# A change to a kernel

A Trainium2 kernel in raw Bass. Each change is traced through the code before it is run; then its result is given, and at the end why.

## The inputs

From the reference program:

~~~python
D_MODEL = 1024
BATCH = 1
SEQ = 1024
DEPTH = 1
GRID_W = 64
CONV_W = 512
CONV_K = 3
N_HEADS = 8
HEAD_DIM = 64
ATTN_W = N_HEADS * HEAD_DIM
WIN_R = 8
WIN_C = 16
Q_ROWS = 8
Q_COLS = 16
K_COLS = 32
N_CBLK = GRID_W // Q_COLS
NEG_INF = -1e30
N_BRANCH = 2
PROJ_W = 3 * CONV_W + 3 * ATTN_W + N_BRANCH * D_MODEL
N_EXPERTS = 32
TOP_K = 4
D_EXPERT = D_MODEL
SWIGLU_ALPHA = 1.702
SWIGLU_LIMIT = 7.0
MOE_BLOCK = 128
NORM_EPS = 1e-6
kernel_name = "hybrid_shortconv_natten_moe_block"
_drawn_inputs = setup_inputs
def setup_inputs(seed: int = 0) -> dict:
    key = jax.random.key(seed)
    ks = jax.random.split(key, 20)
    f32 = jnp.float32
    nrm = lambda k, shape, scale: jax.random.normal(k, shape, f32) * scale
    L, D, E, F = DEPTH, D_MODEL, N_EXPERTS, D_EXPERT
    return {
        'x': nrm(ks[0], (BATCH, SEQ, D), 1.0),
        'norm_mix': 1.0 + nrm(ks[1], (L, D), 0.01),
        'w_in': nrm(ks[2], (L, D, PROJ_W), D ** -0.5),
        'conv_w': nrm(ks[3], (L, CONV_K, CONV_W), CONV_K ** -0.5),
        'w_out_conv': nrm(ks[4], (L, CONV_W, D), CONV_W ** -0.5),
        'q_norm': 1.0 + nrm(ks[5], (L, HEAD_DIM), 0.01),
        'k_norm': 1.0 + nrm(ks[6], (L, HEAD_DIM), 0.01),
        'rpb': nrm(ks[7], (L, N_HEADS, 2 * WIN_R - 1, 2 * WIN_C - 1), 0.02),
        'w_out_attn': nrm(ks[8], (L, ATTN_W, D), ATTN_W ** -0.5),
        'w_o': nrm(ks[9], (L, D, D), D ** -0.5),
        'norm_ffn': 1.0 + nrm(ks[10], (L, D), 0.01),
        'w_router': nrm(ks[11], (L, D, E), D ** -0.5),
        'b_router': nrm(ks[12], (L, E), 0.01),
        'w_gate': nrm(ks[13], (L, E, D, F), D ** -0.5),
        'b_gate': nrm(ks[14], (L, E, F), 0.01),
        'w_up': nrm(ks[15], (L, E, D, F), D ** -0.5),
        'b_up': nrm(ks[16], (L, E, F), 0.01),
        'w_down': nrm(ks[17], (L, E, F, D), F ** -0.5),
        'b_down': nrm(ks[18], (L, E, D), 0.01),
    }
def setup_inputs(seed=0):
    import zlib
    import numpy as np
    out = dict(_drawn_inputs(seed))
    spreads = {}
    factors = {'q_norm': 7.264,
     'k_norm': 8.0,
     'rpb': 17.458,
     'b_gate': 8.0,
     'b_up': 21.606,
     'b_down': 8.0}
    for name, (base, spread) in spreads.items():
        noise = np.random.default_rng([zlib.crc32(name.encode()), seed]).standard_normal(out[name].shape)
        drawn = base * np.exp(spread * noise) if base else spread * noise
        out[name] = __import__('jax').numpy.asarray(drawn.astype(out[name].dtype))
    for name, factor in factors.items():
        out[name] = (out[name] * factor).astype(out[name].dtype)
    return out
~~~

## The kernel

This version passes the check below. Parts that the changes do not touch are left out, as marked.

~~~python
from contextlib import ExitStack
import numpy as np
import concourse.bass as bass
from concourse import mybir
F32 = mybir.dt.float32
F32R = mybir.dt.float32r
BF16 = mybir.dt.bfloat16
I32 = mybir.dt.int32
U32 = mybir.dt.uint32
ALU = mybir.AluOpType
ACT = mybir.ActivationFunctionType
AX = mybir.AxisListType
P = 128
D = 1024
S = 1024
KT = D // P
# ... lines 17 to 19 left out
GRID_W, ROWS = 64, S // 64
WIN_R, WIN_C = 8, 16
QR, QC = 8, 16
# ... lines 23 to 28 left out
E, TOPK = 32, 4
# ... lines 30 to 44 left out
QD = 256
QT = 32
# ... lines 47 to 83 left out
def build(nc, A, out):
    ctx = ExitStack()
    with ctx:
        def sem(name):
            return ctx.enter_context(nc.semaphore(name))
        def sb(name, shape, dt=F32, where=ctx):
            return where.enter_context(nc.sbuf_tensor(name, shape, dt))
        psum = ctx.enter_context(nc.psum_tensor("psum", [P, 8 * 512], F32))
        bank = [psum[:, 512 * i:512 * i + 512] for i in range(8)]
        h2_rows = nc.dram_tensor("h2_rows", [ROWS_OUT, D], F32).ap()
        bias_parts = nc.dram_tensor("bias_parts", [3, 3, E, D], BF16).ap()
# ... lines 95 to 101 left out
        ones_bf = sb("ones_bf", [P, P], BF16)
# ... lines 103 to 149 left out
        bias_in = vb[:, 0, 0:2, :].rearrange("p a n -> p (a n)")[:, 0:3 * QD]
        bias_rest = vb[:, 1, 0:2, :].rearrange("p a n -> p (a n)")[:, 0:3 * QD]
        bias_bf = [vb[:, 2 + i // 2, 2 * (i % 2), :].bitcast(BF16)[:, 0:3 * QD] for i in range(3)]
# ... lines 153 to 169 left out
        sb("hT_place", [P, KT, S], where=front)
        lo_v = sb("lo_v", [P, 4, S], F32R, where=front)
        tiles_vk = sb("tiles_vk", [P, 2, 2, S], F32R, where=front)
        sb("vb_place", [P, KT, S], where=front)
        hi_vq = sb("hi_vq", [P, 4, S], F32R, where=front)
        tiles_q = sb("tiles_q", [P, 2, 2, S], F32R, where=front)
        hi_k = sb("hi_k", [P, 4, S], F32R, where=front)
        front.close()
        gates = ExitStack()
        h_parts = sb("h_parts", [P, KT, S], F32R, where=gates)
        mixed_hi = sb("mixed_hi", [P, KT, S], F32R, where=gates)
        vb_parts = sb("vb_parts", [P, KT, S], F32R, where=gates)
        yo_parts = sb("yo_parts", [P, KT, S], F32R, where=gates)
        gate_hi = sb("gate_hi", [P, 2, 2 * D], F32R, where=gates)
        merge_hi = sb("merge_hi", [P, D], F32R, where=gates)
        gates.close()
        route = ExitStack()
        sb("h2T_junk_place", [P, 4, S], where=route)
        topi_f = sb("topi_f", [P, TT, TOPK], where=route)
        oh = sb("oh", [P, TT, TOPK, E], where=route)
        negmax = sb("negmax", [P, TT], where=route)
        ev = sb("ev", [P, TT, TOPK], where=route)
        esum = sb("esum", [P, TT], where=route)
        einv = sb("einv", [P, TT], where=route)
        gk = sb("gk", [P, 2, TOPK], where=route)
        ohg = sb("ohg", [P, 2, TOPK, E], where=route)
        gsm = sb("gsm", [P, 2, 2, E], where=route)
        routed_bf = sb("routed_bf", [P, TT, E], BF16, where=route)
        rt = sb("rt", [P, TT, E], where=route)
        rt2 = sb("rt2", [P, TT, E], where=route)
        pos = sb("pos", [P, TT, E], where=route)
        count = sb("count", [P, E], where=route)
        npass = sb("npass", [P, E], where=route)
        scan = sb("scan", [P, 2, 16 + E], where=route)
        pexc = sb("pexc", [P, E], where=route)
        pass_e = sb("pass_e", [P, 4, E], where=route)
        pass_c = sb("pass_c", [P, 8], where=route)
        route.close()
        moe = ExitStack()
        xg = sb("xg", [P, D], where=moe)
        xgb = sb("xgb", [P, QD], where=moe)
        aT_hi = sb("aT_hi", [P, KT, P], F32R, where=moe)
        aT_lo = sb("aT_lo", [P, KT, P], F32R, where=moe)
        aTb = sb("aTb", [P, 2, P], where=moe)
        xTb = sb("xTb", [P, 2, P], where=moe)
        gtb = sb("gtb", [P, QD], where=moe)
        gt = sb("gt", [P, D], where=moe)
        ut = sb("ut", [P, D], where=moe)
        st = sb("st", [P, D], where=moe)
        xT_hi = sb("xT_hi", [P, KT, P], F32R, where=moe)
        xT_lo = sb("xT_lo", [P, KT, P], F32R, where=moe)
        utb = sb("utb", [P, QD], where=moe)
# ... lines 222 to 229 stand in the diff
        islot = sb("islot", [P, 12], where=moe)
        itmp = sb("itmp", [P, 4, 2], where=moe)
        gsum = sb("gsum", [P, 2], where=moe)
        idx_new = sb("idx_new", [P, 2], U32, where=moe)
        idx_cur = sb("idx_cur", [P, 2], U32, where=moe)
        gate_cur = sb("gate_cur", [P, 2], where=moe)
        rows_new = sb("rows_new", [P, 4], where=moe)
        rows_next = sb("rows_next", [P, 4], where=moe)
        rows_cur = sb("rows_cur", [P, 4], where=moe)
        warm = sb("warm", [P, 1], where=moe)
        w_hi = sb("w_hi", [P, SPLIT, CH], F32R, where=moe)
        w_lo = sb("w_lo", [P, SPLIT, CH], F32R, where=moe)
        moe.close()
        def front_tile(n):
            place = tiles_vk if n < 2 * TT else tiles_q
            return [place[:, n % 2, i, :].rearrange("p (k t) -> p k t", k=KT) for i in range(2)]
        def front_hi(it):
            return (hi_vq, hi_k, hi_vq)[it // 2][:, 2 * (it % 2):2 * (it % 2) + 2, :].rearrange("p a n -> p (a n)")
        def front_lo(it):
            return lo_v[:, 2 * it:2 * it + 2, :].rearrange("p a n -> p (a n)") if it < 2 else ring_lo[:, it % MSLOT, :]
        h_hi = [vb_parts[:, :, HALF[0]], h_parts[:, :, HALF[0]]]
        h_lo = [h_parts[:, :, HALF[0]], h_parts[:, :, HALF[1]]]
        yo_hi = [mixed_hi[:, :, HALF[1]], vb_parts[:, :, HALF[0]]]
        yo_lo = [yo_parts[:, :, HALF[0]], yo_parts[:, :, HALF[1]]]
        mixed_lo = [vb_parts[:, :, HALF[1]], yo_parts[:, :, HALF[0]]]
        wo_hi_late = vb_parts[:, :, HALF[0]]
        consts_in = sem("consts_in"); masks_in = sem("masks_in")
        tile_hi = sem("tile_hi"); tile_lo = sem("tile_lo"); front_hi_ok = sem("front_hi_ok"); front_lo_ok = sem("front_lo_ok")
        made = sem("made")
        pool_c = sem("pool_c")
        zero_out = sem("zero_out")
        x_in = [sem(f"x_in{i}") for i in range(2)]
        w_in = [sem(f"w_in{i}") for i in range(MSLOT)]
        xsq = sem("xsq"); xvar = sem("xvar"); xrs = sem("xrs"); xnorm = sem("xnorm")
        xtr = sem("xtr"); xev = sem("xev")
        proj = sem("proj")
        qsq = sem("qsq"); qred = sem("qred"); qvar = sem("qvar"); qrs = sem("qrs"); qnorm = sem("qnorm"); qtr = sem("qtr"); qev = sem("qev")
        gain_ok = sem("gain_ok"); gain_in = sem("gain_in")
        vev = sem("vev"); v_moved = sem("v_moved")
        win_in = sem("win_in"); bias_ok = sem("bias_ok")
        sc = sem("sc"); smin = sem("smin"); sexp = sem("sexp"); sinv = sem("sinv"); snorm = sem("snorm")
        ptr = sem("ptr"); pev = sem("pev"); pvd = sem("pvd"); oev = sem("oev")
        uev = sem("uev"); cmul = sem("cmul"); cconv = sem("cconv"); bmul = sem("bmul")
        mtile = sem("mtile"); msig = sem("msig"); h_hi_ok = sem("h_hi_ok"); h_lo_ok = sem("h_lo_ok"); gate_hi_ok = sem("gate_hi_ok"); gate_lo_ok = sem("gate_lo_ok"); mmul = sem("mmul"); madd = sem("madd"); mhi = sem("mhi"); mixd = sem("mixd")
        yo_hi_ok = sem("yo_hi_ok"); yo_lo_ok = sem("yo_lo_ok"); merge_hi_ok = sem("merge_hi_ok"); merge_lo_ok = sem("merge_lo_ok"); wo_hi_ok = sem("wo_hi_ok"); wo_lo_ok = sem("wo_lo_ok")
        e_mm = sem("e_mm"); xe_in = [sem(f"xe_in{i}") for i in range(2)]; e_x1 = sem("e_x1"); e_sq = sem("e_sq"); e_var = sem("e_var"); e_rs = sem("e_rs")
        e_xn = sem("e_xn"); e_tr = sem("e_tr"); e_ht = sem("e_ht"); e_lg = sem("e_lg"); e_lc = sem("e_lc"); e_mx = sem("e_mx"); e_ix = sem("e_ix")
        x1_out = [sem(f"x1_out{i}") for i in range(2)]; h2_out = [sem(f"h2_out{i}") for i in range(2)]
        f_dve = sem("f_dve"); f_nm = sem("f_nm"); f_exp = sem("f_exp"); f_pe = sem("f_pe"); f_bf = sem("f_bf"); f_gate = sem("f_gate"); f_slot = sem("f_slot"); f_col = sem("f_col"); f_row = sem("f_row"); table_ok = sem("table_ok"); f_first = sem("f_first"); f_num = sem("f_num")
        bias_ld = sem("bias_ld"); bias_dv = sem("bias_dv"); bias_st = sem("bias_st"); rows_ok = sem("rows_ok")
        g_w = [sem(f"g_w{i}") for i in range(NSLOT)]
        g_warm = sem("g_warm"); g_hi = sem("g_hi"); g_lo = sem("g_lo"); g_chunk = sem("g_chunk")
        g_bgu = sem("g_bgu"); g_bd = sem("g_bd")
        g_gu = sem("g_gu"); g_ev = sem("g_ev"); g_sig = sem("g_sig"); g_mul = sem("g_mul"); g_act = sem("g_act")
        g_atr = sem("g_atr"); g_ahi = sem("g_ahi"); g_alo = sem("g_alo"); g_d = sem("g_d"); g_y = sem("g_y")
# ... lines 285 to 303 left out
        for k2 in range(4):
            items.append([(wo[:, 2 * k2:2 * k2 + 2, :], 0, 2, D)])
# ... lines 306 to 338 left out
        def hold(e, s, value):
            e.wait_ge(s, value)
            e.sem_inc(held, 1)
        block = ctx.enter_context(nc.Block())
        @block.sync
        def _(e):
            e.dma_start(xt[0], A["x"][0:P, :]).then_inc(x_in[0], 16)
            e.dma_start(xt[1], A["x"][P:2 * P, :]).then_inc(x_in[1], 16)
            for dst, src in ((nmix[:, :], A["nmix"]), (convw[:, :], A["convw"]),
                             (gain[:, :], A["qkgain"]), (br_b[:, :], A["b_r"].to_broadcast([P, E])), (nffnc[:, :], A["nffnc"]),
                             (wr[:, :, :], A["w_r"].rearrange("(k p) n -> p k n", p=P))):
                e.dma_start(dst, src).then_inc(consts_in, 16)
# ... lines 351 to 357 left out
            for j, b in enumerate(("b_gate", "b_up", "b_down")):
                e.dma_start(bias_in[:, QD * j:QD * j + QD], A[b].rearrange("e (s n) -> (e s) n", s=4)).then_inc(bias_ld, 16)
# ... lines 360 to 365 left out
            for dst in (out, h2_rows):
                for r in (S, S + P):
                    e.dma_start(dst[r:r + P, :], zeros).then_inc(zero_out, 16)
            e.wait_ge(bias_dv, 5)
            for i in range(3):
                for j in range(3):
                    e.dma_start(bias_parts[j, i, :, :].rearrange("e (s n) -> (e s) n", s=4), bias_bf[i][:, QD * j:QD * j + QD]).then_inc(bias_st, 16)
            for n in range(4, 6):
                load_item(n)
            e.wait_ge(vev, TT)
            e.wait_ge(bias_st, 144)
            e.wait_ge(zero_out, 64)
            e.wait_ge(made, 9)
            for cb in range(4):
                for i in range(4):
                    p0 = 64 * (i % 2) + COL_BASE[cb]
                    e.dma_start(vb[32 * i:32 * i + 32, cb, :, :], vnat[p0:p0 + 32, i // 2:TT:2, :]).then_inc(v_moved, 16)
            e.wait_ge(proj, 2 * TT)
            e.dma_start(masks[:, :, :], A["masks"].rearrange("p (v n) -> p v n", v=6)).then_inc(masks_in, 16)
            for n in range(6, 10):
                load_item(n)
            for n in range(10, NI):
                load_item(n)
            wg = A["w_gate"].rearrange("e (k p) n -> p e k n", p=P)
            wu = A["w_up"].rearrange("e (k p) n -> p e k n", p=P)
            wd = A["w_down"].rearrange("e (k p) n -> p e k n", p=P)
            def load_gate_up(p, c0, k, ex):
                _, slot, _, _ = chunk_at(p, c0)
                for j, w in enumerate((wg, wu)):
                    src = w[:, bass.ds(ex, 1), k:k + 1, :].rearrange("p e k n -> p (e k n)")
                    e.dma_start(ring[:, slot, D * j:D * j + D], src).then_inc(g_w[slot], 16)
            for t in range(TT):
                if t == 0:
                    e.wait_ge(oev, pairs)
                    e.wait_ge(mixd, 16)
                    e.dma_start(gain_row, A["nffn"].to_broadcast([P, D])).then_inc(gain_in, 16)
                    e.dma_start(xe[0], A["x"][0:P, :]).then_inc(xe_in[0], 16)
                    e.dma_start(xe[1], A["x"][P:2 * P, :]).then_inc(xe_in[1], 16)
                e.wait_ge(e_x1, 2 * t + 2)
                e.dma_start(out[P * t:P * t + P, :], xe[t % 2]).then_inc(x1_out[t % 2], 16)
                if t == TT - 1:
                    e.wait_ge(e_mm, 2 * TT)
                    for k in range(2):
                        load_gate_up(0, k, k, 0)
                e.wait_ge(e_xn, t + 1)
                e.dma_start(h2_rows[P * t:P * t + P, :], xn[t % 2]).then_inc(h2_out[t % 2], 16)
                if t + 2 < TT:
                    e.wait_ge(x1_out[t % 2], 16 * (t // 2 + 1))
                    e.wait_ge(e_tr, t + 1)
                    e.dma_start(xe[t % 2], A["x"][P * (t + 2):P * (t + 3), :]).then_inc(xe_in[t % 2], 16)
            def load_down(p, c0, c, ex):
                _, slot, _, _ = chunk_at(p, c0)
                for j in range(2):
# ... lines 419 to 428 stand in the diff
            for k in range(2, MSLOT):
                load_gate_up(0, k, k, 0)
            load_bias_gu(0)
            e.wait_ge(x1_out[0], 16 * TT // 2)
            e.wait_ge(x1_out[1], 16 * TT // 2)
            e.wait_ge(h2_out[0], 16 * TT // 2)
            e.wait_ge(h2_out[1], 16 * TT // 2)
            e.wait_ge(e_tr, TT)
            e.wait_ge(g_gat, 16)
            e.wait_ge(g_gatb, 16)
            for k in range(MSLOT, NSLOT):
                load_gate_up(0, k, k, 0)
            e.wait_ge(table_ok, 1)
            n_loop = e.value_load(table[0:1, 2 * NT:2 * NT + 1], min_val=1, max_val=MAX_PASSES - 1)
            for k in range(NSLOT, GU_CHUNKS):
                room(0, k)
                load_gate_up(0, k, k, 0)
            def loads_of_pass(p):
                ex = e.value_load(table[0:1, bass.ds(p, 1)], min_val=0, max_val=E - 1)
                exn = e.value_load(table[0:1, bass.ds(p + 1, 1)], min_val=0, max_val=E - 1)
                for k in range(GU_CHUNKS):
                    room(p, 8 + k)
                    load_gate_up(p, 8 + k, k, exn)
                    if k == 6:
                        load_bias_gu(exn)
                for c in range(D_CHUNKS):
                    room(p, 16 + c)
                    load_down(p, 16 + c, c, ex)
                    if c == 0:
                        load_bias_d(ex)
            with e.Fori(0, n_loop) as p:
                loads_of_pass(p)
            loads_of_pass(n_loop)
            exl = e.value_load(table[0:1, bass.ds(n_loop + 1, 1)], min_val=0, max_val=E - 1)
            for c in range(D_CHUNKS):
                room(n_loop + 1, 8 + c)
                load_down(n_loop + 1, 8 + c, c, exl)
            hold(e, g_d, 2 * n_loop + 4)
            load_bias_d(exl)
            e.wait_ge(zero_out, 64)
            e.wait_ge(x1_out[0], 16 * TT // 2)
            e.wait_ge(x1_out[1], 16 * TT // 2)
        @block.gpsimd
        def _(e):
            e.sem_inc(g_free, 1)
            e.memset(ident[:, :], 0.0).then_inc(pool_c, 1)
            e.memset(tri_bf[:, :], 1.0).then_inc(pool_c, 1)
            e.memset(ones_bf[:, :], 1.0).then_inc(pool_c, 1)
            e.memset(half[:, :], -0.5).then_inc(pool_c, 1)
            e.memset(zero_bf[:, :], 0.0).then_inc(pool_c, 1)
            e.iota(iota_i[:, 0:P], pattern=[[1, P]], base=1, channel_multiplier=0).then_inc(pool_c, 1)
            e.iota(iota_i[:, P:PICKS], pattern=[[0, 4], [1, QT]], base=P + 1, channel_multiplier=0).then_inc(pool_c, 1)
# ... lines 481 to 540 left out
            def pick_tokens(n, many=TT):
                hold(e, g_col, n)
                hold(e, g_imm, n)
                for t in range(many):
                    e.tensor_scalar(pick[:, t, :], iota_bf[:, :], slot_col[:, t, :], None, ALU.is_equal).then_inc(g_pick, 1)
            def gather(n, first):
                hold(e, g_rows, n + 1)
                if not first:
                    hold(e, g_xtr, n)
                e.indirect_dma_start(out=xg[:, :], out_offset=None, in_=h2_rows,
                                     in_offset=bass.IndirectOffsetOnAxis(ap=idx_new[:, 0:1], axis=0)).then_inc(g_gat, 16)
                e.indirect_dma_start(out=xgb[:, :], out_offset=None, in_=h2_quarters,
                                     in_offset=bass.IndirectOffsetOnAxis(ap=idx_new[:, 1:2], axis=0)).then_inc(g_gatb, 16)
            def scatter(n1):
                hold(e, g_y, 2 * n1 + 2)
                e.indirect_dma_start(out=out, out_offset=bass.IndirectOffsetOnAxis(ap=idx_cur[:, 0:1], axis=0),
                                     in_=ys[:, :], in_offset=None, compute_op=ALU.add).then_inc(g_sc, 16)
                e.indirect_dma_start(out=out_quarters, out_offset=bass.IndirectOffsetOnAxis(ap=idx_cur[:, 1:2], axis=0),
                                     in_=ysb[:, :], in_offset=None, compute_op=ALU.add).then_inc(g_scb, 16)
            def scattered(n):
                hold(e, g_sc, 16 * n)
                hold(e, g_scb, 16 * n)
# ... lines 563 to 580 left out
            hold(e, g_y, 2 * n_loop + 5)
            e.indirect_dma_start(out=out_quarters, out_offset=bass.IndirectOffsetOnAxis(ap=idx_cur[:, 1:2], axis=0),
                                 in_=ysb[:, :], in_offset=None, compute_op=ALU.add).then_inc(g_scb, 16)
            hold(e, g_y, 2 * n_loop + 6)
            e.indirect_dma_start(out=out, out_offset=bass.IndirectOffsetOnAxis(ap=idx_cur[:, 0:1], axis=0),
# ... lines 586 to 588 left out
        def _(e):
# ... lines 590 to 619 left out
            def transposed(n):
# ... lines 621 to 625 left out
                else:
                    for i in range(2):
                        rb, r = (2 * t + i) // QR, (2 * t + i) % QR
                        dst = qkT[:, 4:8, 512 * rb:512 * rb + 512].rearrange("p h (b q) -> p h b q", b=4)[:, :, :, QC * r:QC * r + QC]
                        ins = e.activation(dst, src[:, :, GRID_W * i:GRID_W * i + GRID_W].rearrange("p h (b c) -> p h b c", b=4),
# ... lines 631 to 680 left out
            def round_merge_weights(n):
# ... lines 682 to 684 left out
                e.activation(merge_hi[:, :], ring[:, (IT_MERGE + 2 * n + 1) % MSLOT, 0:D], ACT.Copy).then_inc(merge_hi_ok, 1)
# ... lines 686 to 760 left out
            def sigmoid(n, hb):
                hold(e, g_ev, 2 * n + 1)
# ... lines 763 to 765 left out
            def act_rows(n, hb, at, at_b, hi=aT_hi, small=aTb):
                hold(e, g_atr, n + 1)
# ... lines 768 to 771 left out
            def y_out(n1, hb):
                e.wait_ge(g_free, n1 + 1)
                e.wait_ge(g_shift, n1 + 1)
                e.wait_ge(g_d, 2 * n1 + 1)
                e.activation(ys[:, 0:512], bank[4][:, :], ACT.Copy, scale=gate_cur[:, 0:1]).then_inc(g_y, 1)
                with e.If(hb > 0):
                    e.activation(ysb[:, :], bank[7][:, 0:QD], ACT.Copy, scale=gate_cur[:, 1:2])
                e.wait_ge(g_d, 2 * n1 + 2)
                e.activation(ys[:, 512:D], bank[5][:, :], ACT.Copy, scale=gate_cur[:, 0:1]).then_inc(g_y, 1)
# ... lines 781 to 795 left out
            with e.Fori(0, n_loop) as p:
                e.wait_ge(g_warm, 1 + p)
                e.activation(warm[:, :], half[:, 0:1], ACT.Sigmoid).then_inc(g_warm, 1)
                hb = e.value_load(table[0:1, bass.ds(p + NT, 1)], min_val=0, max_val=1)
                hbn = e.value_load(table[0:1, bass.ds(p + (NT + 1), 1)], min_val=0, max_val=1)
                round_weights(p, 8 + 2, False)
                with e.If(p > 0):
                    hbl = e.value_load(table[0:1, bass.ds(p + (NT - 1), 1)], min_val=0, max_val=1)
# ... lines 804 to 816 left out
            hbl = e.value_load(table[0:1, bass.ds(n_loop + (NT - 1), 1)], min_val=0, max_val=1)
            hbm = e.value_load(table[0:1, bass.ds(n_loop + NT, 1)], min_val=0, max_val=1)
            hbe = e.value_load(table[0:1, bass.ds(n_loop + (NT + 1), 1)], min_val=0, max_val=1)
# ... lines 820 to 836 left out
            hold(e, g_d, 2 * n_loop + 5)
            with e.If(hbe > 0):
                e.activation(ysb[:, :], bank[2][:, 0:QD], ACT.Copy, scale=gate_cur[:, 1:2])
            e.activation(ys[:, 0:512], bank[3][:, :], ACT.Copy, scale=gate_cur[:, 0:1]).then_inc(g_y, 1)
            e.wait_ge(g_d, 2 * n_loop + 6)
            e.activation(ys[:, 512:D], bank[6][:, :], ACT.Copy, scale=gate_cur[:, 0:1]).then_inc(g_y, 1)
        @block.vector
        def _(e):
            def x_norm(t):
                e.wait_ge(xsq, t + 1)
                e.tensor_scalar(var[:, t:t + 1], ss[:, t:t + 1], 1.0 / D, EPS, ALU.mult, ALU.add).then_inc(xvar, 1)
# ... lines 848 to 860 left out
            def row_terms():
                e.wait_ge(made, 6)
                for i in range(3):
                    e.tensor_scalar(quarter[:, i:i + 1], dum[:, 0:1], float(DUMMY + QT * (i + 1)), None, ALU.is_ge).then_inc(rows_ok, 1)
# ... lines 865 to 872 left out
                e.scalar_tensor_tensor(out=row_base[:, 1:2], in0=quarter[:, 3:4], scalar=float(-QT), in1=dum[:, 0:1], op0=ALU.mult, op1=ALU.add).then_inc(rows_ok, 1)
# ... lines 874 to 946 left out
            def attn_out(n):
# ... lines 948 to 951 left out
                dst = oT[:, hp, :].rearrange("p (r c) -> p r c", c=GRID_W)
                e.tensor_copy(dst[:, QR * rb:QR * rb + QR, QC * cb:QC * cb + QC],
# ... lines 954 to 1005 left out
            def rest_of_merge_weights(n):
                e.wait_ge(merge_hi_ok, n + 1)
                s = (IT_MERGE + 2 * n + 1) % MSLOT
                e.tensor_tensor(ring_lo[:, s, 0:D], ring[:, s, 0:D], merge_hi[:, :].bitcast(F32), ALU.subtract).then_inc(merge_lo_ok, 1)
# ... lines 1010 to 1101 left out
            for t in range(TT):
# ... lines 1103 to 1113 left out
                e.tensor_scalar(var[:, t:t + 1], ss[:, t:t + 1], 1.0 / D, EPS, ALU.mult, ALU.add).then_inc(e_var, 1)
# ... lines 1115 to 1172 left out
            def slots_of(n, ex):
# ... lines 1174 to 1176 left out
                e.tensor_scalar(slot_col[:, :, :], slot_of[:, :, bass.ds(ex, 1)], base[:, 0:1], None, ALU.add).then_inc(g_col, 1)
            def evacuate(n, hb):
                hold(e, g_gu, 2 * n + 1)
                with e.If(hb > 0):
                    e.tensor_scalar(gtb[:, :], bank[6][:, 0:QD], LIMIT, None, ALU.min)
                    e.tensor_scalar(utb[:, :], bank[6][:, QD:2 * QD], LIMIT, -LIMIT, ALU.min, ALU.max)
                e.tensor_scalar(gt[:, :], psum[:, 0:D], LIMIT, None, ALU.min).then_inc(g_ev, 1)
                e.wait_ge(g_gu, 2 * n + 2)
                e.tensor_scalar(ut[:, :], psum[:, D:2 * D], LIMIT, -LIMIT, ALU.min, ALU.max).then_inc(g_ev, 1)
            def swiglu(n, hb):
                hold(e, g_sig, n + 1)
# ... lines 1188 to 1190 left out
                hold(e, g_mul, n + 1)
# ... lines 1192 to 1287 left out
            with e.Fori(0, n_loop) as p:
                hb = e.value_load(table[0:1, bass.ds(p + NT, 1)], min_val=0, max_val=1)
                hbn = e.value_load(table[0:1, bass.ds(p + (NT + 1), 1)], min_val=0, max_val=1)
                exn = e.value_load(table[0:1, bass.ds(p + 3, 1)], min_val=0, max_val=E - 1)
# ... lines 1292 to 1310 left out
            hbm = e.value_load(table[0:1, bass.ds(n_loop + NT, 1)], min_val=0, max_val=1)
            hbe = e.value_load(table[0:1, bass.ds(n_loop + (NT + 1), 1)], min_val=0, max_val=1)
# ... lines 1313 to 1333 left out
        def _(e):
            e.sem_inc(g_d, 2)
# ... lines 1336 to 1443 left out
            def parts(dst, w_up, w_rest, up, rest, start, stop):
                e.matmul(dst, w_up, up, start=start, stop=False)
                e.matmul(dst, w_up, rest, start=False, stop=False)
                return e.matmul(dst, w_rest, up, start=False, stop=stop)
# ... lines 1448 to 1489 left out
            def router(t):
# ... lines 1491 to 1493 left out
                dst = bank[6][:, E * (t % 2):E * (t % 2) + E]
                for k in range(KT):
                    ins = e.matmul(dst, h2T[t % 2][:, k, :], wr[:, k, :], start=(k == 0), stop=(k == KT - 1))
                ins.then_inc(e_lg, 1)
            def nothing(start):
                return e.matmul(bank[7][:, 0:E * TT], ones_bf[:, :], zero_bf[:, 0:1].to_broadcast([P, E * TT]), start=start, stop=not start)
            def positions(t):
# ... lines 1501 to 1503 left out
                e.matmul(bank[7][:, E * (t + 1):E * TT].rearrange("p (r e) -> p r e", e=E), ones_bf[:, :],
# ... lines 1505 to 1508 left out
            def last_positions():
                e.wait_ge(f_bf, TT)
                e.wait_ge(e_x1, 2 * TT)
                e.matmul(bank[0][:, 0:E], tri_bf[:, :], routed_bf[:, TT - 1, :], start=True, stop=True)
                e.matmul(bank[0][:, E:2 * E], ones_bf[:, :], routed_bf[:, TT - 1, :], start=True, stop=True).then_inc(f_pe, 1)
            def out_products(t, i, ks):
                for k in ks:
                    j, at = k // 2, D * (k % 2) + 512 * i
                    if t < 2:
                        e.wait_ge(wo_lo_ok, j + 1)
                    lo = mixed_lo[0][:, k, P * t:P * t + P] if t < 4 else mixed_lo[1][:, k, P * (t - 4):P * (t - 4) + P]
                    w_up = gate_hi[:, j, at:at + 512] if j < 2 else wo_hi_late[:, 2 * k - 8 + i, :]
                    w_rest = ring_lo[:, (IT_WO + j) % MSLOT, at:at + 512]
                    dst, hi = bank[2 * (t % 2) + i][:, :], mixed_hi[:, k, P * t:P * t + P]
                    e.matmul(dst, hi, w_up, start=(k == 0), stop=False)
                    e.matmul(dst, hi, w_rest, start=False, stop=False)
                    ins = e.matmul(dst, lo, w_up, start=False, stop=(k == KT - 1))
                return ins
            e.wait_ge(mmul, 30)
            e.wait_ge(mixd, 8)
            for ks in (range(4), range(4, KT)):
                for t in range(2):
                    for i in range(2):
                        ins = out_products(t, i, ks)
                        if KT - 1 in ks:
                            ins.then_inc(e_mm, 1)
            h2_transpose(0)
            router(0)
            for t in range(2, TT):
                e.wait_ge(e_x1, 2 * (t - 1))
                if t == 4:
                    e.wait_ge(mixd, 16)
                for i in range(2):
                    out_products(t, i, range(KT)).then_inc(e_mm, 1)
                    if i == 0:
                        h2_transpose(t - 1)
                router(t - 1)
                positions(t - 2)
            h2_transpose(TT - 1)
            router(TT - 1)
            positions(TT - 2)
            last_positions()
            def first_sums(c0, at):
                for b in range(2):
                    for t in range(TT):
                        ins = e.matmul(bank[6][:, at + 3 * b:at + 3 * b + 3], pick[:, t, P * b:P * b + P], rows_bf[:, t, 0, c0:c0 + 3],
                                       start=(t == 0), stop=(t == TT - 1))
                return ins
            e.wait_ge(g_pick, TT)
            first_sums(0, 0).then_inc(f_num, 1)
            e.wait_ge(f_gate, TT // 2)
            first_sums(3, 8).then_inc(g_imm, 1)
            def pass_rows():
# ... lines 1562 to 1568 stand in the diff
                for b in range(2):
                    for t in range(TT):
                        ins = e.matmul(bank[at][:, 6 * b:6 * b + 6], pick[:, t, P * b:P * b + P],
                                       rows_bf[:, t, bass.ds(ex, 1), :].rearrange("p e c -> p (e c)"), start=(t == 0), stop=(t == TT - 1))
                ins.then_inc(g_imm, 1)
            def rows_transpose(n, at, at_b):
                e.wait_ge(g_gat, 16 * n + 16)
                e.wait_ge(g_gatb, 16 * n + 16)
                if at == 0:
                    e.wait_ge(g_ev, 2 * n)
                for k in range(KT):
                    e.transpose(bank[at + k // 4][:, P * (k % 4):P * (k % 4) + P], xg[:, P * k:P * k + P], ident[:, :])
                for i in range(2):
                    ins = e.transpose(bank[at_b][:, P * i:P * i + P], xgb[:, P * i:P * i + P], ident[:, :])
                ins.then_inc(g_xtr, 1)
            def product(dst, hi, lo, w_up, w_rest, start, stop):
                e.matmul(dst, hi, w_up, start=start, stop=False)
                e.matmul(dst, hi, w_rest, start=False, stop=False)
                return e.matmul(dst, lo, w_up, start=False, stop=stop)
            def gate_up(p, c0, k, extra, hi=xT_hi, lo=xT_lo, small=xTb, halves=False):
                at, _, hs, _ = chunk_at(p, c0)
                e.wait_ge(g_lo, at + 1)
                for kb in extra:
                    pair = ring[:, (c0 + kb - k) % NSLOT, :].rearrange("p (g n) -> p g n", g=2)
                    for j in range(4):
                        e.matmul(bank[6][QT * j:QT * j + QT, :].rearrange("p (g n) -> p g n", g=2), small[:, kb % 2, QT * (kb // 2):QT * (kb // 2) + QT],
                                 pair[:, :, QD * j:QD * j + QD], start=(kb == 0), stop=False)
                for i in range(4):
                    if halves and i == 2:
                        e.wait_ge(g_ev, 2 * p + 2)
                    if hi is aT_hi and k == 0 and i == 3:
                        e.wait_ge(table_ok, 1)
                    ins = product(bank[i][:, :], hi[:, k, :], lo[:, k, :], w_hi[:, hs, 512 * i:512 * i + 512], w_lo[:, hs, 512 * i:512 * i + 512],
# ... lines 1602 to 1614 stand in the diff
                e.wait_ge(g_act, n + 1)
                hold(e, g_y, 2 * n + 2)
                with e.If(hb > 0):
                    for i in range(2):
                        e.transpose(bank[at_b][:, P * i:P * i + P], utb[:, P * i:P * i + P], ident[:, :])
                for k in range(KT):
                    ins = e.transpose(bank[at + k // 4][:, P * (k % 4):P * (k % 4) + P], ut[:, P * k:P * k + P], ident[:, :])
                ins.then_inc(g_atr, 1)
            def down(p, c0, c, b):
                at, slot, hs, _ = chunk_at(p, c0)
                e.wait_ge(g_lo, at + 1)
                if b:
                    for k in (2 * c, 2 * c + 1):
                        off = D * (k % 2)
                        for j in range(4):
                            e.matmul(bank[7][QT * j:QT * j + QT, 0:QD], aTb[:, k % 2, QT * (k // 2):QT * (k // 2) + QT],
                                     ring[:, slot, off + QD * j:off + QD * j + QD], start=(k == 0), stop=False)
                for k in (2 * c, 2 * c + 1):
                    for h in range(2):
                        at0 = D * (k % 2) + 512 * h
# ... lines 1635 to 1646 stand in the diff
            hb0 = e.value_load(first_b[0:1, 0:1], min_val=0, max_val=1)
            def first_gate_up(b):
                rows_transpose(0, 4, 7)
                pass_rows()
                e.wait_ge(g_copy, 1)
                for k in range(GU_CHUNKS):
                    if k % 4 == 0:
                        e.wait_ge(g_xlo, 1 + k // 4)
                    gate_up(0, k, k, (k,) if b else (), aT_hi, aT_lo, aTb)
                    if k == 2:
                        ex1 = e.value_load(table[0:1, 1:2], min_val=0, max_val=E - 1)
                        slot_rows(1, ex1, 7)
                    if k == 6:
                        rows_transpose(1, 4, 7)
                gate_up_bias(0, b)
            with e.If(hb0 > 0):
                first_gate_up(True)
            with e.If(hb0 < 1):
                first_gate_up(False)
            n_loop = e.value_load(table[0:1, 2 * NT:2 * NT + 1], min_val=1, max_val=MAX_PASSES - 1)
            ex2 = e.value_load(table[0:1, 2:3], min_val=0, max_val=E - 1)
            e.wait_ge(g_xhi, 4)
            slot_rows(2, ex2, 7)
            with e.Fori(0, n_loop) as p:
                e.wait_ge(g_ev, 2 * p + 1)
                e.wait_ge(g_xlo, 2 * p + 4)
                gate_up(p, 8, 0, (), halves=True)
                hbn = e.value_load(table[0:1, bass.ds(p + (NT + 1), 1)], min_val=0, max_val=1)
                hb = e.value_load(table[0:1, bass.ds(p + NT, 1)], min_val=0, max_val=1)
                ex3 = e.value_load(table[0:1, bass.ds(p + 3, 1)], min_val=0, max_val=E - 1)
                hold(e, g_rows, p + 3)
                def gate_up_first(b):
                    for k in range(1, 4):
                        gate_up(p, 8 + k, k, extra_of(k, b))
                def gate_up_rest(b):
                    for k in range(4, GU_CHUNKS):
                        gate_up(p, 8 + k, k, extra_of(k, b))
                    gate_up_bias(p + 1, b)
                def down_all(b):
                    for c in range(D_CHUNKS):
                        down(p, 16 + c, c, b)
                        if c == 1:
                            rows_transpose(p + 2, 0, 2)
                        if c == 2:
                            slot_rows(p + 3, ex3, 6)
                    down_bias(p, b)
                with e.If(hbn > 0):
                    gate_up_first(True)
                with e.If(hbn < 1):
                    gate_up_first(False)
                act_transpose(p, hb, 4, 7)
                with e.If(hbn > 0):
                    gate_up_rest(True)
                with e.If(hbn < 1):
                    gate_up_rest(False)
                e.wait_ge(g_alo, 2 * p + 2)
                with e.If(hb > 0):
                    down_all(True)
                with e.If(hb < 1):
                    down_all(False)
            hbm = e.value_load(table[0:1, bass.ds(n_loop + NT, 1)], min_val=0, max_val=1)
            hbe = e.value_load(table[0:1, bass.ds(n_loop + (NT + 1), 1)], min_val=0, max_val=1)
            def last_gate_up(ks, b):
                for k in ks:
                    gate_up(n_loop, 8 + k, k, extra_of(k, b))
                if GU_CHUNKS - 1 in ks:
                    gate_up_bias(n_loop + 1, b)
            def down_but_one(cs, b):
                for c in cs:
                    down(n_loop, 16 + c, c, b)
                if D_CHUNKS - 1 in cs:
                    down_bias(n_loop, b)
            def last_act_transpose():
                hold(e, g_act, n_loop + 2)
                with e.If(hbe > 0):
                    for i in range(2):
                        e.transpose(bank[2][:, P * i:P * i + P], utb[:, P * i:P * i + P], ident[:, :])
                for k in range(KT):
                    ins = e.transpose(bank[k // 4][:, P * (k % 4):P * (k % 4) + P], ut[:, P * k:P * k + P], ident[:, :])
                ins.then_inc(g_atr, 1)
            def last_down(b):
                for h in range(2):
                    dst = bank[3 + 3 * h][:, :]
                    for c in range(D_CHUNKS):
                        at, slot, hs, _ = chunk_at(n_loop, 20 + c)
                        if h == 0:
                            e.wait_ge(g_lo, at + 1)
                        for k in (2 * c, 2 * c + 1):
                            off = D * (k % 2)
                            if b and h == 0:
                                for j in range(4):
                                    e.matmul(bank[2][QT * j:QT * j + QT, 0:QD], xTb[:, k % 2, QT * (k // 2):QT * (k // 2) + QT],
                                             ring[:, slot, off + QD * j:off + QD * j + QD], start=(k == 0), stop=False)
# ... lines 1740 to 1750 stand in the diff
            hold(e, g_rows, n_loop + 3)
            with e.If(hbe > 0):
                last_gate_up(range(1, 4), True)
            with e.If(hbe < 1):
                last_gate_up(range(1, 4), False)
            act_transpose(n_loop, hbm, 4, 7)
            with e.If(hbe > 0):
                last_gate_up(range(4, GU_CHUNKS), True)
            with e.If(hbe < 1):
                last_gate_up(range(4, GU_CHUNKS), False)
            hold(e, g_alo, 2 * n_loop + 2)
            with e.If(hbm > 0):
                down_but_one(range(D_CHUNKS - 1), True)
            with e.If(hbm < 1):
                down_but_one(range(D_CHUNKS - 1), False)
            last_act_transpose()
            with e.If(hbm > 0):
                down_but_one((D_CHUNKS - 1,), True)
            with e.If(hbm < 1):
                down_but_one((D_CHUNKS - 1,), False)
            hold(e, g_alo, 2 * n_loop + 4)
            with e.If(hbe > 0):
                last_down(True)
            with e.If(hbe < 1):
                last_down(False)
_INPUTS = ["x", "nmix", "w_in", "convw", "w_oc", "qkgain", "windows", "w_oa", "w_o", "nffn", "nffnc", "w_r", "b_r",
           "w_gate", "b_gate", "w_up", "b_up", "w_down", "b_down"]
def kernel(**inputs):
    import concourse.bacc as _bacc
    import ml_dtypes
    from concourse.bass_utils import run_bass_kernel_spmd as _run
    arrays = {n: np.ascontiguousarray(a) for n, a in layout(inputs).items()}
    arrays["masks"] = window_masks().astype(ml_dtypes.bfloat16)
    nc = _bacc.Bacc("TRN2", target_bir_lowering=False, num_devices=1)
    aps = {n: nc.dram_tensor(f"in_{n}", arrays[n].shape, mybir.dt.from_np(arrays[n].dtype), kind="ExternalInput").ap()
           for n in _INPUTS + ["masks"]}
    out = nc.dram_tensor("out_rows", [ROWS_OUT, D], F32, kind="ExternalOutput").ap()
    build(nc, aps, out)
    r = _run(nc, [{f"in_{n}": arrays[n] for n in _INPUTS + ["masks"]}], core_ids=[0])
    return r.results[0]["out_rows"][:S].reshape(1, S, D)
~~~

## The check

Each version is built for the chip and then run in the instruction-level simulator with its race detector on. The run must end, and the outputs must be finite and agree with the reference within bounds. A version can fail by a data race, a semaphore race, a deadlock, NaN or inf, wrong values, a read of memory that it has not written, or a refusal by the build. The simulator fills memory that was never written with NaN and refuses most reads of bytes that still belong to an earlier tile.

## Change 1, to the kernel above

~~~diff
--- before.py
+++ after.py
@@ -222,8 +222,8 @@
         stb = sb("stb", [P, QD], where=moe)
         ys = sb("ys", [P, D], where=moe)
         ysb = sb("ysb", [P, QD], where=moe)
-        brow_gu = sb("brow_gu", [3, 2 * D], BF16, where=moe)
-        brow_d = sb("brow_d", [3, D], BF16, where=moe)
+        brow_gu = sb("brow_gu", [P, 2 * D], BF16, where=moe)
+        brow_d = sb("brow_d", [P, D], BF16, where=moe)
         pick = sb("pick", [P, TT, PICKS], BF16, where=moe)
         slot_col = sb("slot_col", [P, TT, 1], where=moe)
         base = sb("base", [P, 1], where=moe)
@@ -419,10 +419,14 @@
                     src = wd[:, bass.ds(ex, 1), 2 * c + j:2 * c + j + 1, :].rearrange("p e k n -> p (e k n)")
                     e.dma_start(ring[:, slot, D * j:D * j + D], src).then_inc(g_w[slot], 16)
             def load_bias_gu(ex):
-                e.dma_start(brow_gu[:, :].rearrange("i (j n) -> i j n", j=2),
+                e.dma_start(brow_gu[0:3, :].rearrange("i (j n) -> i j n", j=2),
                             bias_parts[0:2, :, bass.ds(ex, 1), :].rearrange("j i e n -> i j (e n)")).then_inc(g_bgu, 16)
+                for i in range(1, 4):
+                    e.dma_start(brow_gu[QT * i:QT * i + 3, 512 * i:512 * i + 512],
+                                bias_parts[i // 2, :, bass.ds(ex, 1), 512 * (i % 2):512 * (i % 2) + 512].rearrange("i e n -> i (e n)")).then_inc(g_bgu, 16)
             def load_bias_d(ex):
-                e.dma_start(brow_d[:, :], bias_parts[2, :, bass.ds(ex, 1), :].rearrange("i e n -> i (e n)")).then_inc(g_bd, 16)
+                e.dma_start(brow_d[0:3, :], bias_parts[2, :, bass.ds(ex, 1), :].rearrange("i e n -> i (e n)")).then_inc(g_bd, 16)
+                e.dma_start(brow_d[QT:QT + 3, 512:D], bias_parts[2, :, bass.ds(ex, 1), 512:D].rearrange("i e n -> i (e n)")).then_inc(g_bd, 16)
             def room(p, c0):
                 c = c0 - NSLOT
                 hold(e, g_chunk, 12 * p + (c + 1 + (c in PAIRED)))
@@ -1562,7 +1566,7 @@
                 e.wait_ge(f_col, 1)
                 e.matmul(bank[3][0:1, 0:P], pass_c[:, 1:2], ident[:, :], start=True, stop=True).then_inc(f_row, 1)
                 e.matmul(bank[3][0:1, P:2 * P], pass_c[:, 3:4], ident[:, :], start=True, stop=True).then_inc(f_row, 1)
-            gu_bias = brow_gu[:, :].rearrange("i (j n) -> i j n", j=2)
+            gu_bias = brow_gu[0:3, :].rearrange("i (j n) -> i j n", j=2)
             def slot_rows(n, ex, at):
                 e.wait_ge(g_pick, TT * n + TT)
                 e.wait_ge(g_rows, n)
@@ -1602,13 +1606,13 @@
                                   k == 0, False)
                 ins.then_inc(g_chunk, 1)
             def gate_up_bias(n, b):
-                hold(e, g_bgu, 16 * n + 16)
+                hold(e, g_bgu, 64 * n + 64)
                 if b:
                     for j in range(4):
                         e.matmul(bank[6][QT * j:QT * j + QT, :].rearrange("p (g n) -> p g n", g=2), ones_bf[0:3, 0:QT],
                                  gu_bias[:, :, QD * j:QD * j + QD], start=False, stop=True)
                 for i in range(4):
-                    ins = e.matmul(bank[i][:, :], ones_bf[0:3, :], brow_gu[:, 512 * i:512 * i + 512], start=False, stop=True)
+                    ins = e.matmul(bank[i][:, :], ones_bf[QT * i:QT * i + 3, :], brow_gu[QT * i:QT * i + 3, 512 * i:512 * i + 512], start=False, stop=True)
                     if i % 2 == 1:
                         ins.then_inc(g_gu, 1)
             def act_transpose(n, hb, at, at_b):
@@ -1635,12 +1639,12 @@
                         ins = product(bank[4 + h][:, :], aT_hi[:, k, :], aT_lo[:, k, :], w_hi[:, hs, at0:at0 + 512], w_lo[:, hs, at0:at0 + 512], k == 0, False)
                 ins.then_inc(g_chunk, 1)
             def down_bias(n, b):
-                hold(e, g_bd, 16 * n + 16)
+                hold(e, g_bd, 32 * n + 32)
                 if b:
                     for j in range(4):
-                        e.matmul(bank[7][QT * j:QT * j + QT, 0:QD], ones_bf[0:3, 0:QT], brow_d[:, QD * j:QD * j + QD], start=False, stop=True)
+                        e.matmul(bank[7][QT * j:QT * j + QT, 0:QD], ones_bf[0:3, 0:QT], brow_d[0:3, QD * j:QD * j + QD], start=False, stop=True)
                 for h in range(2):
-                    e.matmul(bank[4 + h][:, :], ones_bf[0:3, :], brow_d[:, 512 * h:512 * h + 512], start=False, stop=True).then_inc(g_d, 1)
+                    e.matmul(bank[4 + h][:, :], ones_bf[QT * h:QT * h + 3, :], brow_d[QT * h:QT * h + 3, 512 * h:512 * h + 512], start=False, stop=True).then_inc(g_d, 1)
             def extra_of(k, b):
                 return (k - 1, k) if b and k % 2 else ()
             e.wait_ge(f_first, 1)
@@ -1740,11 +1744,11 @@
                             at0 = off + 512 * h
                             product(dst, xT_hi[:, k, :], xT_lo[:, k, :], w_hi[:, hs, at0:at0 + 512], w_lo[:, hs, at0:at0 + 512], k == 0, False)
                     if h == 0:
-                        hold(e, g_bd, 16 * n_loop + 32)
+                        hold(e, g_bd, 32 * n_loop + 64)
                         if b:
                             for j in range(4):
-                                e.matmul(bank[2][QT * j:QT * j + QT, 0:QD], ones_bf[0:3, 0:QT], brow_d[:, QD * j:QD * j + QD], start=False, stop=True)
-                    e.matmul(dst, ones_bf[0:3, :], brow_d[:, 512 * h:512 * h + 512], start=False, stop=True).then_inc(g_d, 1)
+                                e.matmul(bank[2][QT * j:QT * j + QT, 0:QD], ones_bf[0:3, 0:QT], brow_d[0:3, QD * j:QD * j + QD], start=False, stop=True)
+                    e.matmul(dst, ones_bf[QT * h:QT * h + 3, :], brow_d[QT * h:QT * h + 3, 512 * h:512 * h + 512], start=False, stop=True).then_inc(g_d, 1)
             e.wait_ge(g_ev, 2 * n_loop + 1)
             e.wait_ge(g_xlo, 2 * n_loop + 4)
             gate_up(n_loop, 8, 0, (), halves=True)
~~~

### Trace

1. The hunks in order.
 - `brow_gu` and `brow_d` grow from 3 partitions to `P`. Bytes per partition stay 4096 and 2048.
 - `load_bias_gu` issues four DMAs instead of one: rows 0:3 full, then rows 32i:32i+3, columns 512i:512i+512, for i=1..3. All increment `g_bgu`.
 - `load_bias_d` issues two DMAs: rows 0:3 full, and rows 32:35, columns 512:1024. Both increment `g_bd`.
 - `gu_bias` becomes a view of rows 0:3.
 - `gate_up_bias` waits for 64n+64, and bank i takes its bias from partitions 32i:32i+3.
 - `down_bias` waits for 32n+32, and bank 4+h uses partitions 32h:32h+3.
 - `last_down` waits for 32·n_loop+64, and bank 3+3h uses partitions 32h:32h+3.

2. Space. A tensor takes its bytes on all 128 partitions even when it names three, so the offsets after `ysb` do not move. There is no growth to add up.

3. Do the new DMAs bring the right data? `bias_parts` is [3, 3, E, D], with j first. For i=1 the source is j=0, columns 512:1024, and the destination is columns 512:1024, the second half of gate. For i=2 it is j=1, 0:512, into 1024:1536. For i=3 it is j=1, 512:1024, into 1536:2048. Each source is [3,1,512], folded to [3,512] like its destination. The fold joins a size-1 `e` with stride 1024 to an `n` of 512. `load_gate_up` folds a size-1 `k` whose stride is 131072 over an `n` of 1024, so size-1 axes fold regardless of stride. For `brow_d` the source is j=2, 512:1024, into 512:D. The values match. The DRAM writes precede by `e.wait_ge(bias_st, 144)` on the same issuing engine.

4. Are all bytes read by the matmuls written? Bank 0 reads rows 0:3, columns 0:512. Bank 1 reads 32:35, 512:1024. Bank 2 reads 64:67, 1024:1536. Bank 3 reads 96:99, 1536:2048. Each has its DMA. The `if b` matmuls read rows 0:3 over all columns, from the first DMA. Down reads 0:3, 0:512 and 32:35, 512:1024. The stationary `ones_bf` is [P, P] and `e.memset(ones_bf[:, :], 1.0)` fills every partition. K is 3 on both operands, so unwritten rows such as 35 are not touched.

5. `g_bgu` totals. Loads: one `load_bias_gu(0)`, n_loop in the loop, one in `loads_of_pass(n_loop)`: n_loop+2 loads of 64. First trip: `gate_up_bias(0)` waits for 64, the whole first load. With p=3, `gate_up_bias(4)` waits for 320, five loads. Last: `gate_up_bias(n_loop + 1)` waits for 64·n_loop+128, exactly the total. Each wait asks for all increments so far, so no partial mix from four DMAs meets it unless the next load is already in flight.

6. Can it be? `load_bias_gu(exn)` follows `room(p, 14)`, whose threshold is 12p + (14−NSLOT+1), plus one if paired. The NSLOT line is left out. The code gives bounds: `range(NSLOT, GU_CHUNKS)` follows `range(MSLOT, NSLOT)` after `range(2, MSLOT)`. Slot `(c0 + kb - k) % NSLOT` carries no p, while chunks advance by 12 per pass, which points to 6. The threshold is then at least 12p+9. The first eight chunks give `g_chunk` 8, and `gate_up(p, 8, 0)` brings 12p+9. It is issued after `gate_up_bias(p)`, and the Trainium skill's TensorE page states that matmuls start and complete in program order. So all reads of load p, at every row group, are finished before load p+1 is issued. Neither a data race nor a semaphore race remains there.

7. `g_bd`. Loads: n_loop+1 from `loads_of_pass`, then one for `exl`, 32 each. `down_bias(0)` waits for 32, `down_bias(n_loop)` for 32·n_loop+32, and `last_down` for 32·n_loop+64, the total. Reuse: `room(p, 16)` needs at least 12p+11, which `gate_up(p, 10, 2)` reaches after `down_bias(p - 1)`. The final load follows `hold(e, g_d, 2 * n_loop + 4)`. `g_d` starts at 2 and gains 2 per `down_bias`, so this value needs both matmuls of `down_bias(n_loop)`. Closed.

8. Could the early `load_bias_gu(0)` now hit live bytes at partitions 32 to 98? Offsets inside `moe`: xg and xgb 5120; aT_hi and aT_lo to 13312; aTb and xTb to 15360; gtb to 16384; gt, ut, st to 28672; xT_hi and xT_lo to 36864; utb and stb to 38912; ys to 43008; ysb to 44032. `brow_gu` is 44032:48128 and `brow_d` 48128:50176. The `route` tensors total under 28 KiB, so they stay below. In `gates` the range lies inside `mixed_hi` (32768:65536), last read by `out_products`. The load comes after `e.wait_ge(e_mm, 2 * TT)`, issued at t=7, so all sixteen products are done. Front tensors at those offsets belong to the earlier phase and are full-partition tensors, which the old rows 0:2 already overlapped.

9. Are the operands legal? `lhsT` and `rhs` start at the same partition: 0, 32, 64 or 96. The Trainium skill gives those starts as row tile positions and measures four-row packing at K=32, N=512. M is 128, and the output starts at partition 0, is fp32, and fills one bank. Any extra limit of the builder at 96 is not shown.

10. Do row tiles collide in PSUM? Matmuls in different row groups can run together, and the PSUM page warns that two different row tiles must not write one bank at once. In `gate_up_bias` the four write banks 0, 1, 2, 3, all distinct. The `if b` ones before write bank 6 in row group 0. The earlier `product` into bank 3 uses K=128, all row groups, as do the transposes and products that follow. `down_bias` writes bank 7, then 4 (row 0), then 5 (row 32). `last_down` puts full-row products into bank 6 between its two bias matmuls. No adjacent pair on separate row groups shares a bank.

11. Does the `g_gu` increment still cover bank 0? It sits on i=1, which may overlap i=0. Completion in program order also holds for concurrent tiles, so i=0 is finished when i=1 signals; likewise i=2 and i=3. `evacuate` reads banks 0 and 1 after 2n+1. In down, each h carries its own increment.

12. Accumulation. Every bias matmul has `start=False`, so it adds to columns already written by the products, and the three-row sum is unchanged. Left-out lines might hold another wait on `g_bgu` or `g_bd`; a wait left at the old smaller count would be met sooner, but none is printed.

13. Weighing. No fault is met. The riskiest new access is bank 3's bias read of `brow_gu[96:99, 1536:2048]`: the i=3 DMA writes it, `hold(e, g_bgu, 64 * n + 64)` closes the read, and `room(p, 14)` closes the overwrite. The residual doubt is a builder limit on row position 96. The forecast is a pass.

Verdict before the run: it passes the check (chance of passing: 87 in 100).

### Result

The version passed the check. It also gave the right result on a Trainium2 chip.

## Why change 1 passed

A near version failed with a data race:

~~~text
PsumBankConflict: PSUM bank conflict (core 0): PE WRITE(psum) and the earlier PE WRITE(psum) both use PSUM bank 6, partitions 0-31, and nothing orders them: the earlier instruction is PE instruction #4253 and engine PE is only synchronized with PE instructions through #4188. PSUM collision: two Tensor Engine matmuls from different row tiles (stationary operands at SBUF partitions 0 and 64, tiling mode 32x32) write the same PSUM bank quadrant (partitions 0-31 and 0-31) without ordering. The PE array runs different row tiles of one tiling mode concurrently; on trn2 this is NRT error 1004 (PSUM_COLLISION) at 4 or more fp32 columns per matmul and silently wrong sums at 1-2 columns.
[cut]
~~~

From that version to this one (the hunks that bear on the fault; 2 others are left out):

~~~diff
--- before.py
+++ after.py
@@ -223,6 +223,6 @@
         ys = sb("ys", [P, D], where=moe)
         ysb = sb("ysb", [P, QD], where=moe)
-        brow_gu = sb("brow_gu", [P, 512], BF16, where=moe)
-        brow_d = sb("brow_d", [P, 512], BF16, where=moe)
+        brow_gu = sb("brow_gu", [P, 2 * D], BF16, where=moe)
+        brow_d = sb("brow_d", [P, D], BF16, where=moe)
         pick = sb("pick", [P, TT, PICKS], BF16, where=moe)
         slot_col = sb("slot_col", [P, TT, 1], where=moe)
@@ -420,9 +420,12 @@
                     e.dma_start(ring[:, slot, D * j:D * j + D], src).then_inc(g_w[slot], 16)
             def load_bias_gu(ex):
-                for i in range(4):
-                    e.dma_start(brow_gu[QT * i:QT * i + 3, :], bias_parts[i // 2, :, bass.ds(ex, 1), 512 * (i % 2):512 * (i % 2) + 512].rearrange("i e n -> i (e n)")).then_inc(g_bgu, 16)
+                e.dma_start(brow_gu[0:3, :].rearrange("i (j n) -> i j n", j=2),
+                            bias_parts[0:2, :, bass.ds(ex, 1), :].rearrange("j i e n -> i j (e n)")).then_inc(g_bgu, 16)
+                for i in range(1, 4):
+                    e.dma_start(brow_gu[QT * i:QT * i + 3, 512 * i:512 * i + 512],
+                                bias_parts[i // 2, :, bass.ds(ex, 1), 512 * (i % 2):512 * (i % 2) + 512].rearrange("i e n -> i (e n)")).then_inc(g_bgu, 16)
             def load_bias_d(ex):
-                for h in range(2):
-                    e.dma_start(brow_d[QT * h:QT * h + 3, :], bias_parts[2, :, bass.ds(ex, 1), 512 * h:512 * h + 512].rearrange("i e n -> i (e n)")).then_inc(g_bd, 16)
+                e.dma_start(brow_d[0:3, :], bias_parts[2, :, bass.ds(ex, 1), :].rearrange("i e n -> i (e n)")).then_inc(g_bd, 16)
+                e.dma_start(brow_d[QT:QT + 3, 512:D], bias_parts[2, :, bass.ds(ex, 1), 512:D].rearrange("i e n -> i (e n)")).then_inc(g_bd, 16)
             def room(p, c0):
                 c = c0 - NSLOT
@@ -1564,4 +1567,5 @@
                 e.matmul(bank[3][0:1, 0:P], pass_c[:, 1:2], ident[:, :], start=True, stop=True).then_inc(f_row, 1)
                 e.matmul(bank[3][0:1, P:2 * P], pass_c[:, 3:4], ident[:, :], start=True, stop=True).then_inc(f_row, 1)
+            gu_bias = brow_gu[0:3, :].rearrange("i (j n) -> i j n", j=2)
             def slot_rows(n, ex, at):
                 e.wait_ge(g_pick, TT * n + TT)
@@ -1605,11 +1609,9 @@
                 hold(e, g_bgu, 64 * n + 64)
                 if b:
-                    for g in range(2):
-                        for j in range(4):
-                            r = QT * (2 * g + j // 2)
-                            e.matmul(bank[6][QT * j:QT * j + QT, QD * g:QD * g + QD], ones_bf[r:r + 3, 0:QT],
-                                     brow_gu[r:r + 3, QD * (j % 2):QD * (j % 2) + QD], start=False, stop=True)
+                    for j in range(4):
+                        e.matmul(bank[6][QT * j:QT * j + QT, :].rearrange("p (g n) -> p g n", g=2), ones_bf[0:3, 0:QT],
+                                 gu_bias[:, :, QD * j:QD * j + QD], start=False, stop=True)
                 for i in range(4):
-                    ins = e.matmul(bank[i][:, :], ones_bf[QT * i:QT * i + 3, :], brow_gu[QT * i:QT * i + 3, :], start=False, stop=True)
+                    ins = e.matmul(bank[i][:, :], ones_bf[QT * i:QT * i + 3, :], brow_gu[QT * i:QT * i + 3, 512 * i:512 * i + 512], start=False, stop=True)
                     if i % 2 == 1:
                         ins.then_inc(g_gu, 1)
~~~

The easiest place to break is the quarter bias in `gate_up_bias`. Its four matmuls all write bank 6, while the main biases are now spread over row tiles 0, 32, 64 and 96. In this version the quarter bias keeps one row tile: stationary `ones_bf[0:3, 0:QT]`, moving `gu_bias[:, :, QD * j:QD * j + QD]`, one matmul per quadrant j. That needs all 2048 columns on rows 0:3, which the full-width `brow_gu[0:3, :]` DMA supplies.

The near version kept only 512 columns per row group. It took `r = QT * (2 * g + j // 2)` and wrote `bank[6][QT * j:QT * j + QT, ...]` twice. At j=0 the two writes come from r=0 (g=0) and r=64 (g=1), both to partitions 0-31. That fits the message's partitions 0 and 64, bank 6 and 32x32 mode, so this is the likely pair; disjoint columns do not help.

The rule is in both the message and the PSUM page: different row tiles of one tiling mode must not write one bank quadrant unordered. The four main biases are safe because tiles 0, 32, 64 and 96 write banks 0, 1, 2 and 3. In `down_bias`, tiles 0 and 32 write banks 4 and 5, and bank 7 is written from tile 0.

The trace in hindsight. The forecast was right. Step 10 decided it: it listed the banks that the row tiles of `gate_up_bias` and `down_bias` write and placed the quarter biases "in row group 0". It closed on adjacent pairs; the near version's likely pair is four matmuls apart, but the bank list covers that too. Recounted: `g_bgu` ends at 64·n_loop+128 and `g_bd` at 32·n_loop+64; `brow_gu` lies at 44032:48128 and `brow_d` at 48128:50176; the `route` tensors sum to 27296 bytes, under 28 KiB. Step 6 inferred the unprinted NSLOT from the printed ranges and the slot expression, and step 12 left open an unseen wait on `g_bgu` or `g_bd`. The pass settles the doubt of steps 9 and 13 over row position 96: the build accepts it, and the chip run gave the right result.

To carry over. When small-K matmuls are moved to different row tiles, list for each PSUM bank and quadrant every row tile that writes it with no ordering between, including writes to disjoint columns and pairs that are not adjacent. Spreading is sound where each row tile has its own bank, and extra matmuls that share a bank quadrant with no ordering between should stay on one row tile.
